# Two modulated layers with conv/gating mixer, pooling mixer and gated feed-forward

A Trainium2 kernel in Tile, and a series of changes to it. Each change is traced through the code, then its result is given.

The kernel keeps 256 tokens in two 128-row tiles and streams the projection weights from HBM in 512-wide blocks, each split by ScalarE and VectorE into a high and a low part that TensorE multiplies into PSUM banks. `chain`, `unit` and `pair` accumulate over the contraction. Generators in `self.bg` compute modulation columns and gates in the background, stepped by `tick` or forced by `finish`. Short follow-up work, such as transposing a product for the next matmul, is queued in `self.late` and traced by the next `after_unit`. Pools with fixed buffer counts hold every tile, PSUM is divided as 4 + 2 + 1 + 1 banks, and Tile derives the semaphores and slot waits from the traced reads and writes.

## The inputs

The reference program's inputs, by name, type and shape:

~~~text
x: float32 [1, 256, 2048]
c: float32 [1, 2048]
ada_w: float32 [2, 2048, 12288]
ada_b: float32 [2, 12288]
norm_mix_g: float32 [2, 2048]
norm_ffn_g: float32 [2, 2048]
ab_w_in: float32 [1, 2048, 4096]
a_conv_w: float32 [1, 31, 1024]
a_conv_b: float32 [1, 1024]
a_norm_g: float32 [1, 1024]
a_norm_b: float32 [1, 1024]
b_norm_g: float32 [1, 1024]
b_norm_b: float32 [1, 1024]
b_w_s: float32 [1, 8, 128, 128]
b_bias: float32 [1, 8, 128]
ab_w_out: float32 [1, 2048, 2048]
pool_w: float32 [1, 4, 512, 512]
pool_scale: float32 [1, 2048]
ffn_w1: float32 [2, 2048, 5632]
ffn_w3: float32 [2, 2048, 5632]
ffn_w2: float32 [2, 5632, 2048]
final_g: float32 [2048]
~~~

## The kernel

This version passes the check below.

~~~python
from contextlib import ExitStack
import concourse.bass as bass
import concourse.tile as tile
from concourse import mybir
from concourse.masks import make_identity
from concourse._compat import with_exitstack
F32 = mybir.dt.float32
F32R = mybir.dt.float32r
AF = mybir.ActivationFunctionType
ALU = mybir.AluOpType
PSUM = bass.MemoryType.PSUM
P = 128
D = 2048
KT = D // P
T = 256
NB = T // P
DFF = 5632
DH = D // 2
HT = DH // P
CW = 31
PADA = CW - 1
PADC = 16
EPS = 1e-6
RAW, HL = 5, 4
RATES = 1.0, 0.75, 0.5
WINDOWS = (2, 4, 8, 16)
SH1, SC1, G1, SH2, SC2, G2 = range(6)
class Trunk:
    def __init__(self, ctx, tc, ins, out):
        self.ctx, self.tc, self.nc = ctx, tc, tc.nc
        self.i, self.out = ins, out
        self.bg = []
        self.credit = 0.0
        self.late = []
        def pool(name, bufs, **kw):
            return ctx.enter_context(tc.tile_pool(name=name, bufs=bufs, **kw))
        self.cpool = pool("const", 1)
        self.xpool = pool("resid", 1)
        self.apool = pool("act", 1)
        self.rawp = pool("raw", RAW)
        self.hip = pool("whi", HL)
        self.lop = pool("wlo", HL)
        self.accp = pool("acc", 1)
        self.gp = pool("gate", 2)
        self.wk = pool("work", 2)
        self.mmp = pool("mmp", 4, space=PSUM)
        self.tpp = pool("tpp", 2, space=PSUM)
        self.adap = pool("adap", 1, space=PSUM)
        self.msp = pool("msp", 1, space=PSUM)
    def consts(self):
        nc, c = self.nc, self.cpool
        i = self.i
        stage = c.tile([P, P], F32, name="stage")
        nc.vector.memset(stage, 0.0)
        rows = {}
        r = 0
        def put(name, ap, n):
            nonlocal r
            nc.scalar.dma_start(out=stage[r : r + n, :], in_=ap)
            rows[name] = r
            r += n
        put("c", i["c"].rearrange("a (k p) -> (a k) p", p=P), KT)
        put("mix_g", i["norm_mix_g"].rearrange("l (k p) -> (l k) p", p=P), 2 * KT)
        put("ffn_g", i["norm_ffn_g"].rearrange("l (k p) -> (l k) p", p=P), 2 * KT)
        put("conv_b", i["a_conv_b"].rearrange("l (k p) -> (l k) p", p=P), HT)
        put("a_g", i["a_norm_g"].rearrange("l (k p) -> (l k) p", p=P), HT)
        put("a_b", i["a_norm_b"].rearrange("l (k p) -> (l k) p", p=P), HT)
        put("b_bias", i["b_bias"].rearrange("l h t -> (l h) t"), HT)
        self.x = []
        for b in range(NB):
            xb = self.xpool.tile([P, D], F32, name=f"x{b}")
            nc.sync.dma_start(out=xb, in_=i["x"][0, b * P : (b + 1) * P, :])
            self.x.append(xb)
        self.ident = c.tile([P, P], F32, name="ident")
        make_identity(nc, self.ident)
        self.ones = c.tile([P, P], F32, name="ones")
        nc.vector.memset(self.ones, 1.0)
        self.mhalf = c.tile([P, 1], F32, name="mhalf")
        nc.gpsimd.memset(self.mhalf, -0.5)
        self.pick = c.tile([P, 1], F32, name="pick")
        nc.gpsimd.memset(self.pick, 0.0)
        for j in range(4):
            nc.gpsimd.memset(self.pick[32 * j : 32 * j + 1, :], 1.0)
        ps = self.msp.tile([P, 512], F32, name="ps_c", tag="ms")
        nc.tensor.transpose(ps[:, :P], stage, self.ident)
        cols = c.tile([P, P], F32, name="cols")
        nc.vector.tensor_copy(cols, ps[:, :P])
        self.col = lambda name, k: cols[:, rows[name] + k : rows[name] + k + 1]
        self.cols = lambda name, k, n: cols[:, rows[name] + k : rows[name] + k + n]
        self.adab = c.tile([P, 2, 6 * KT], F32, name="adab")
        for l in range(2):
            st = self.wk.tile([P, P], F32, name="st_b", tag="t", bufs=3)
            nc.scalar.dma_start(out=st[: 6 * KT, :], in_=i["ada_b"][l].rearrange("(k p) -> k p", p=P))
            ps = self.msp.tile([P, 512], F32, name="ps_b", tag="ms")
            nc.tensor.transpose(ps[:, : 6 * KT], st[: 6 * KT, :], self.ident[: 6 * KT, : 6 * KT])
            nc.vector.tensor_copy(self.adab[:, l, :], ps[:, : 6 * KT])
        self.cond = c.tile([P, KT], F32, name="cond")
        nc.scalar.activation(self.cond, self.cols("c", 0, KT), AF.Silu)
    def bands(self, tiles):
        nc = self.nc
        self.band = {}
        for w, t in zip(WINDOWS, tiles):
            nc.gpsimd.memset(t[:, :3, :], 1.0 / w)
            for n in range(w - 1):
                nc.gpsimd.memset(t[:, 0, n : n + 1], 1.0 / (n + 1))
            for part, off in ((0, 0), (1, P), (2, 0)):
                nc.gpsimd.affine_select(
                    out=t[:, part, :], in_=t[:, part, :], compare_op=ALU.is_ge, fill=0.0,
                    base=w - 1 - off, pattern=[[-1, P]], channel_multiplier=1,
                )
                if part != 1:
                    nc.gpsimd.affine_select(
                        out=t[:, part, :], in_=t[:, part, :], compare_op=ALU.is_ge, fill=0.0,
                        base=0, pattern=[[1, P]], channel_multiplier=-1,
                    )
                    nc.gpsimd.tensor_tensor(t[:, part, :], t[:, part, :], self.ident, op=ALU.subtract)
            self.band[w] = t
            ps = self.msp.tile([P, P], F32, name="ps_bs", tag="ms")
            nc.tensor.matmul(ps, self.ones, t[:, 0, :], start=True, stop=True)
            nc.vector.tensor_copy(t[:, 3, :], ps)
    def load_rows(self, src):
        t = self.wk.tile([P, 512], F32, name="brow", tag="brow", bufs=1)
        self.nc.gpsimd.memset(t, 0.0)
        n = src.shape[0] // 512
        self.nc.sync.dma_start(out=t[0 : 32 * n : 32, :], in_=src.rearrange("(j n) -> j n", n=512))
        return t
    def split(self, raw, h):
        nc = self.nc
        hi = self.hip.tile([P, 2, 512], F32R, name="hi", tag="hi")
        lo = self.lop.tile([P, 2, 512], F32R, name="lo", tag="lo")
        part = raw[:, 2 * h : 2 * h + 2, :]
        nc.scalar.copy(hi, part)
        nc.vector.tensor_tensor(lo, part, hi.bitcast(F32), op=ALU.subtract)
        return hi, lo
    def load(self, w, row0, col0):
        raw = self.rawp.tile([P, 4, 512], F32, name="raw", tag="raw")
        self.nc.sync.dma_start(
            out=raw,
            in_=w[row0 : row0 + 512, col0 : col0 + 512].rearrange("(k p) n -> p k n", p=P),
        )
        return raw
    def unit(self, w, row0, col0, act, ps, first, last):
        raw = self.load(w, row0, col0)
        for h in range(2):
            hi, lo = self.split(raw, h)
            for b in range(NB):
                self.products(hi, lo, h, act, b, ps, first)
            for b in range(NB):
                self.products_lo(hi, lo, h, act, b, ps, last)
        self.after_unit()
    def products(self, hi, lo, h, act, b, ps, first):
        nc = self.nc
        for k in range(2):
            kk = 2 * h + k
            nc.tensor.matmul(ps[b], act[b][0][:, kk, :], hi[:, k, :], start=first and kk == 0, stop=False)
            nc.tensor.matmul(ps[b], act[b][1][:, kk, :], hi[:, k, :], start=False, stop=False)
    def products_lo(self, hi, lo, h, act, b, ps, last):
        for k in range(2):
            kk = 2 * h + k
            self.nc.tensor.matmul(
                ps[b], act[b][0][:, kk, :], lo[:, k, :], start=False, stop=last and kk == 3
            )
    def pair(self, w, cells, ps, first, last):
        parts = []
        for row0, col0, act in cells:
            raw = self.load(w, row0, col0)
            parts.append([self.split(raw, h) for h in range(2)])
        for b in range(NB):
            for u, (_, _, act) in enumerate(cells):
                for h in range(2):
                    hi, lo = parts[u][h]
                    self.products(hi, lo, h, act, b, ps, first and u == 0)
                    self.products_lo(hi, lo, h, act, b, ps, last and u == 1)
        self.after_unit()
        self.tick()
    def chain(self, w, cells, ps, head=False, tail=False):
        n, u = len(cells), 0
        while u < n:
            if (head and u == 0) or (tail and u == n - 2):
                self.pair(w, cells[u : u + 2], ps, u == 0, u + 2 == n)
                u += 2
            else:
                self.unit(w, *cells[u], ps, u == 0, u + 1 == n)
                u += 1
    def after_unit(self):
        late, self.late = self.late, []
        for f in late:
            f()
        self.tick()
    def banks(self):
        return [self.mmp.tile([P, 512], F32, name=f"mm{b}", tag="mm") for b in range(NB)]
    def tick(self):
        self.credit += self.rate
        while self.credit >= 1.0 and self.bg:
            self.credit -= 1.0
            self.step()
        if not self.bg:
            self.credit = 0.0
    def step(self):
        try:
            next(self.bg[0])
        except StopIteration:
            self.bg.pop(0)
            if self.bg:
                self.step()
    def finish(self, gens):
        while any(g in self.bg for g in gens):
            self.step()
        self.credit = 0.0
    def add(self, *gens):
        self.bg.extend(gens)
        return gens
    def mod(self, l, v, on_pe, then):
        nc = self.nc
        w = self.i["ada_w"][l]
        if on_pe:
            ps = self.adap.tile([P, 512], F32, name="ps_ada", tag="ada")
            for k in range(KT):
                raw = self.rawp.tile([P, 4, 512], F32, name="raw", tag="raw")
                nc.sync.dma_start(
                    out=raw.rearrange("p a n -> p (a n)"), in_=w[k * P : (k + 1) * P, v * D : (v + 1) * D]
                )
                for j in range(4):
                    nc.tensor.matmul(
                        ps[32 * j : 32 * j + 32, :], self.cond[:, k : k + 1].to_broadcast([P, 32]),
                        raw[:, j, :], start=k == 0, stop=k == KT - 1, skip_group_check=True,
                    )
                if k < KT - 1:
                    yield
        else:
            ps = None
            for hh in range(2):
                acc = self.accp.tile([P, DH], F32, name="acc", tag="acc")
                for _ in self.weighed(acc, l, v * D + DH * hh):
                    yield
                if ps is None:
                    ps = self.adap.tile([P, 512], F32, name="ps_ada", tag="ada")
                for j in range(2):
                    o = 32 * (2 * hh + j)
                    nc.tensor.matmul(
                        ps[o : o + 32, :], self.ones[:, :32], acc[:, 512 * j : 512 * j + 512],
                        start=True, stop=True, skip_group_check=True,
                    )
                if hh == 0:
                    yield
        rows = self.wk.tile([P, 512], F32, name="rows", tag="rows", bufs=1)
        nc.vector.tensor_tensor(
            rows, ps, self.load_rows(self.i["ada_b"][l, v * D : (v + 1) * D]), op=ALU.add
        )
        then(rows)
        yield
    def weighed(self, acc, l, col0):
        nc = self.nc
        for u in range(KT // 2):
            raw = self.rawp.tile([P, 4, 512], F32, name="raw", tag="raw")
            r2 = raw.rearrange("p (k a) n -> p k (a n)", k=2)
            nc.sync.dma_start(
                out=r2,
                in_=self.i["ada_w"][l, 2 * u * P : 2 * (u + 1) * P, col0 : col0 + DH].rearrange(
                    "(k p) n -> p k n", p=P
                ),
            )
            for j in range(2):
                k = 2 * u + j
                if k == 0:
                    nc.vector.tensor_scalar(acc, r2[:, j, :], self.cond[:, 0:1], None, op0=ALU.mult)
                else:
                    nc.vector.scalar_tensor_tensor(
                        acc, r2[:, j, :], self.cond[:, k : k + 1], acc, op0=ALU.mult, op1=ALU.add
                    )
            if u < KT // 2 - 1:
                yield
    def mod_full(self, l, v, dst, gname=None):
        for hh in range(2):
            acc = self.accp.tile([P, DH], F32, name="acc", tag="acc")
            for _ in self.weighed(acc, l, v * D + DH * hh):
                yield
            self.put_cols([(acc, self.ones[:, :1])], HT, l, v, HT * hh, dst, gname)
            yield
    def mod_cols(self, l, v, q, on_pe, dst, gname=None):
        nc = self.nc
        if on_pe:
            acc = self.adap.tile([P, 512], F32, name="ps_ada", tag="ada")
        else:
            acc = self.accp.tile([P, 2, 512], F32, name="accq", tag="acc")
        for u in range(4):
            raw = self.load(self.i["ada_w"][l], 512 * u, v * D + 512 * q)
            for j in range(4):
                k = 4 * u + j
                if on_pe:
                    nc.tensor.matmul(
                        acc[32 * j : 32 * j + 32, :], self.cond[:, k : k + 1].to_broadcast([P, 32]), raw[:, j, :],
                        start=u == 0, stop=u == 3, skip_group_check=True,
                    )
                elif k < 2:
                    nc.vector.tensor_scalar(
                        acc[:, k, :], raw[:, j, :], self.cond[:, k : k + 1], None, op0=ALU.mult
                    )
                else:
                    nc.vector.scalar_tensor_tensor(
                        acc[:, k % 2, :], raw[:, j, :], self.cond[:, k : k + 1], acc[:, k % 2, :],
                        op0=ALU.mult, op1=ALU.add,
                    )
            if u < 3:
                yield
        if on_pe:
            rows = self.wk.tile([P, 512], F32, name="rows", tag="rows", bufs=1)
            nc.scalar.copy(rows, acc)
            parts = [(rows, self.pick)]
        else:
            parts = [(acc[:, n, :], self.ones[:, :1]) for n in range(2)]
        self.put_cols(parts, 4, l, v, 4 * q, dst, gname)
        yield
    def put_cols(self, parts, n, l, v, k0, dst, gname):
        nc = self.nc
        ps = self.msp.tile([P, 512], F32, name="ps_col", tag="ms")
        for a in range(n):
            for u, (src, one) in enumerate(parts):
                nc.tensor.matmul(
                    ps[:, a : a + 1], src[:, P * a : P * a + P], one,
                    start=u == 0, stop=u == len(parts) - 1,
                )
        bias = self.adab[:, l, v * KT + k0 : v * KT + k0 + n]
        if gname is None:
            nc.vector.tensor_tensor(dst[:, k0 : k0 + n], ps[:, :n], bias, op=ALU.add)
        else:
            t = self.wk.tile([P, KT], F32, name="sc", tag="sc")
            nc.vector.tensor_tensor(t[:, :n], ps[:, :n], bias, op=ALU.add)
            nc.vector.scalar_tensor_tensor(
                dst[:, k0 : k0 + n], t[:, :n], 1.0, self.cols(gname, l * KT + k0, n),
                op0=ALU.add, op1=ALU.mult,
            )
    def to_bcast(self, rows, dst, n=4):
        nc = self.nc
        for j in range(n):
            ps = self.msp.tile([P, 512], F32, name="ps_bc", tag="ms")
            nc.tensor.matmul(ps, self.ident[:, 32 * j : 32 * j + 1].to_broadcast([P, P]), rows, start=True, stop=True)
            nc.scalar.copy(dst[:, 512 * j : 512 * j + 512], ps)
    def norm_cols(self, l, sc, sh, gname, sc_pe, sh_pe):
        self.gs = self.cpool.tile([P, KT], F32, name=f"gs{l}{sc}")
        self.sh = self.cpool.tile([P, KT], F32, name=f"sh{l}{sh}")
        self.parts = [
            self.add(
                self.mod_cols(l, sc, q, sc_pe, self.gs, gname), self.mod_cols(l, sh, q, sh_pe, self.sh)
            )
            for q in range(4)
        ]
    def bcast(self, l, v, on_pe, dst, times=None):
        def then(rows):
            if times is not None:
                self.nc.vector.tensor_tensor(rows, rows, self.load_rows(times), op=ALU.mult)
            self.to_bcast(rows, dst)
        return self.mod(l, v, on_pe, then)
    def sumsq(self, b, q):
        if q == 0:
            self.ss[b] = self.wk.tile([P, 4], F32, name="ss", tag=f"ss{b}")
        junk = self.wk.tile([P, 512], mybir.dt.bfloat16, name="junk", tag="junk", bufs=1)
        self.nc.scalar.activation(
            junk, self.x[b][:, 512 * q : 512 * q + 512], AF.Square, accum_out=self.ss[b][:, q : q + 1]
        )
    def rstd(self, b):
        nc = self.nc
        s = self.wk.tile([P, 1], F32, name="s", tag=f"s{b}")
        nc.vector.tensor_reduce(s, self.ss[b], axis=mybir.AxisListType.X, op=ALU.add)
        m = self.wk.tile([P, 1], F32, name="m", tag=f"m{b}")
        nc.vector.tensor_scalar(m, s, 1.0 / D, EPS, op0=ALU.mult, op1=ALU.add)
        r = self.wk.tile([P, 1], F32, name="r", tag=f"r{b}")
        nc.gpsimd.tensor_tensor(r, m, self.mhalf, op=ALU.pow)
        return r
    def transposed(self, b, q, r):
        nc = self.nc
        xr = self.wk.tile([P, 512], F32, name="xr", tag="t", bufs=3)
        nc.vector.tensor_scalar(xr, self.x[b][:, 512 * q : 512 * q + 512], r, None, op0=ALU.mult)
        ps = self.tpp.tile([P, 4, P], F32, name="tp", tag="tp")
        for a in range(4):
            nc.tensor.transpose(ps[:, a, :], xr[:, P * a : P * a + P], self.ident)
        return ps
    def act_tiles(self, b, q):
        hi = self.apool.tile([P, 4, P], F32R, name=f"ah{b}{q}")
        lo = self.apool.tile([P, 4, P], F32R, name=f"al{b}{q}")
        return hi, lo
    def split_act(self, src, hi, lo):
        self.nc.scalar.copy(hi, src)
        self.nc.vector.tensor_tensor(lo, src, hi.bitcast(F32), op=ALU.subtract)
    def scaled(self, src, q, b, gs, sh):
        nc = self.nc
        h = self.wk.tile([P, 4, P], F32, name="h32", tag="h32")
        for a in range(4):
            k = 4 * q + a
            nc.scalar.activation(
                h[:, a, :], src[:, a, :], AF.Identity, scale=gs[:, k : k + 1], bias=sh[:, k : k + 1]
            )
        hi, lo = self.act_tiles(b, q)
        self.split_act(h, hi, lo)
        return hi, lo
    def normed(self, gs, sh):
        act = [[None] * NB for _ in range(4)]
        for b in range(NB):
            r = self.rstd(b)
            for q in range(4):
                act[q][b] = self.scaled(self.transposed(b, q, r), q, b, gs, sh)
        return act
    def started(self, w_cols, xT, rate):
        for b in range(NB):
            r = self.rstd(b)
            for q in range(4):
                self.nc.scalar.copy(xT[b][q], self.transposed(b, q, r))
        self.rate = 0.0
        ps = [self.banks(), self.banks()]
        ps.append([self.tpp.tile([P, 512], F32, name=f"mt{b}", tag="tp") for b in range(NB)])
        act = []
        for q in range(4):
            self.finish(self.parts[q])
            act.append([self.scaled(xT[b][q], q, b, self.gs, self.sh) for b in range(NB)])
            for u, (w, col0) in enumerate(w_cols):
                self.unit(w, 512 * q, col0, act[q], ps[u], q == 0, q == 3)
        self.rate = rate
        return act, ps
    def to_act(self, src, hi, lo):
        nc = self.nc
        ps = self.tpp.tile([P, 4, P], F32, name="tp", tag="tp")
        for a in range(4):
            nc.tensor.transpose(ps[:, a, :], src[:, P * a : P * a + P], self.ident)
        nc.scalar.copy(hi, ps)
        nc.vector.tensor_tensor(lo, ps, hi.bitcast(F32), op=ALU.subtract)
    def residual(self, ps, g, q, b, squares):
        nc = self.nc
        t = self.wk.tile([P, 512], F32, name="gy", tag="t", bufs=3)
        xs = self.x[b][:, 512 * q : 512 * q + 512]
        nc.vector.tensor_tensor(t, ps, g[:, 512 * q : 512 * q + 512], op=ALU.mult)
        nc.vector.tensor_tensor(xs, xs, t, op=ALU.add)
        if squares:
            self.sumsq(b, q)
    def mixer_ab(self):
        nc, i = self.nc, self.i
        with ExitStack() as s:
            p = s.enter_context(self.tc.tile_pool(name="ab", bufs=1))
            aT = p.tile([P, HT, PADA + T], F32, name="aT")
            nc.gpsimd.memset(aT[:, :, :PADA], 0.0)
            wcT = p.tile([P, HT, P], F32, name="wcT")
            cw = p.tile([P, HT, 32], F32, name="cw")
            bgb = self.gp.tile([P, D], F32, name="bgb", tag="gate")
            bg, bb = bgb[:, :DH], bgb[:, DH:]
            raw = self.rawp.tile([P, 4, 512], F32, name="raw", tag="raw")
            ws = raw[:, :2, :].rearrange("p a (h s) -> p (a h) s", s=P)
            nc.sync.dma_start(out=ws, in_=i["b_w_s"][0].rearrange("h t s -> t h s"))
            cwr = raw[:, 2:, :].rearrange("p a n -> p (a n)")
            nc.sync.dma_start(out=cwr[:CW, :], in_=i["a_conv_w"][0])
            nc.gpsimd.affine_select(
                out=ws, in_=ws, compare_op=ALU.is_ge, fill=0.0, base=0,
                pattern=[[0, HT], [-1, P]], channel_multiplier=1,
            )
            for hh in range(2):
                ps = self.tpp.tile([P, 4, P], F32, name="tp", tag="tp")
                for a in range(4):
                    nc.tensor.transpose(ps[:, a, :], ws[:, 4 * hh + a, :], self.ident)
                nc.vector.tensor_copy(wcT[:, 4 * hh : 4 * hh + 4, :], ps)
                ps = self.tpp.tile([P, 4, P], F32, name="tp", tag="tp")
                for a in range(4):
                    k = 4 * hh + a
                    nc.tensor.transpose(ps[:, a, :CW], cwr[:CW, k * P : k * P + P], self.ident[:CW, :CW])
                nc.vector.tensor_copy(cw[:, 4 * hh : 4 * hh + 4, :CW], ps[:, :, :CW])
            self.to_bcast(self.load_rows(i["b_norm_g"][0]), bg, 2)
            self.to_bcast(self.load_rows(i["b_norm_b"][0]), bb, 2)
            w_in = i["ab_w_in"][0]
            xT = [
                p.tile([P, KT, P], F32, name=f"xT{b}", tag="co" if b else "v").rearrange("p (q a) t -> p q a t", a=4)
                for b in range(NB)
            ]
            act, held = self.started(
                [(w_in, 0), (w_in, DH), (w_in, 512)], [[xT[b][:, q] for q in range(4)] for b in range(NB)],
                RATES[0],
            )
            co = p.tile([P, HT, T], F32, name="co", tag="co")
            vv = p.tile([P, NB, DH], F32, name="vv", tag="v")
            v = [vv[:, b, :] for b in range(NB)]
            def proj(col0):
                ps = self.banks()
                self.chain(w_in, [(512 * q, col0, act[q]) for q in range(4)], ps)
                return ps
            def gated(q, pv, pg):
                for b in range(NB):
                    sg = self.wk.tile([P, 512], F32, name="sg", tag="s1")
                    nc.scalar.activation(sg, pg[b], AF.Sigmoid)
                    at = self.wk.tile([P, 512], F32, name="at", tag="hm")
                    nc.vector.tensor_tensor(at, sg, pv[b], op=ALU.mult)
                    def post(at=at, q=q, b=b):
                        ps = self.msp.tile([P, 4, P], F32, name="tp", tag="ms")
                        for a in range(4):
                            nc.tensor.transpose(ps[:, a, :], at[:, P * a : P * a + P], self.ident)
                        nc.scalar.copy(aT[:, 4 * q : 4 * q + 4, PADA + b * P : PADA + (b + 1) * P], ps)
                    self.late.append(post)
            gated(0, held[0], held[1])
            gated(1, held[2], proj(DH + 512))
            def conv():
                for t0 in range(0, HT, 2):
                    for j in range(CW):
                        for k in (t0, t0 + 1):
                            src = aT[:, k, j : j + T]
                            if j == 0:
                                nc.vector.tensor_scalar(
                                    co[:, k, :], src, cw[:, k, 0:1], self.col("conv_b", k),
                                    op0=ALU.mult, op1=ALU.add,
                                )
                            else:
                                nc.vector.scalar_tensor_tensor(
                                    co[:, k, :], src, cw[:, k, j : j + 1], co[:, k, :],
                                    op0=ALU.mult, op1=ALU.add,
                                )
            for q in range(2):
                pv = proj(D + DH + 512 * q)
                for b in range(NB):
                    nc.scalar.copy(v[b][:, 512 * q : 512 * q + 512], pv[b])
            for b in range(NB):
                st = self.wk.tile([P, 2, nc.vector.BN_STATS_DIM], F32, name="st", tag="st")
                for q in range(2):
                    nc.vector.bn_stats(out=st[:, q, :], in_=v[b][:, 512 * q : 512 * q + 512])
                mv = self.wk.tile([P, nc.vector.BN_AGGR_DIM], F32, name="mv", tag="mv")
                nc.vector.bn_aggr(out=mv, in_=st)
                m = self.wk.tile([P, 1], F32, name="m", tag=f"m{b}")
                nc.vector.tensor_scalar(m, mv[:, 1:2], EPS, None, op0=ALU.add)
                nc.gpsimd.tensor_tensor(m, m, self.mhalf, op=ALU.pow)
                nc.vector.tensor_scalar(v[b], v[b], mv[:, 0:1], m, op0=ALU.subtract, op1=ALU.mult)
                nc.vector.tensor_tensor(v[b], v[b], bg, op=ALU.mult)
                nc.vector.tensor_tensor(v[b], v[b], bb, op=ALU.add)
            def mix(b):
                for hh in range(2):
                    ps = self.tpp.tile([P, 4, P], F32, name="tp", tag="tp")
                    for a in range(4):
                        h = 4 * hh + a
                        nc.tensor.matmul(ps[:, a, :], wcT[:, h, :], v[b][:, h * P : h * P + P], start=True, stop=True)
                    for a in range(4):
                        h = 4 * hh + a
                        nc.scalar.activation(
                            v[b][:, h * P : h * P + P], ps[:, a, :], AF.Identity, bias=self.col("b_bias", h)
                        )
            self.late.append(lambda: [mix(b) for b in range(NB)])
            mixT = [[None] * NB for _ in range(4)]
            for q in range(2):
                pu = proj(D + 512 * q)
                for b in range(NB):
                    bo = self.wk.tile([P, 512], F32, name="bo", tag="hm")
                    nc.vector.tensor_tensor(bo, v[b][:, 512 * q : 512 * q + 512], pu[b], op=ALU.mult)
                    mixT[2 + q][b] = self.mix_tiles(b, 2 + q)
                    self.late.append(lambda bo=bo, t=mixT[2 + q][b]: self.to_act(bo, *t))
            w_out = i["ab_w_out"][0]
            def out_half(half):
                for n in range(4):
                    ps = self.banks()
                    self.chain(
                        w_out, [(512 * q, 512 * n, mixT[q]) for q in (2 * half, 2 * half + 1)], ps,
                        tail=half == 0 and n == 3,
                    )
                    for b in range(NB):
                        self.residual(ps[b], self.g1, n, b, half == 0)
            self.finish(self.gen_g1)
            out_half(1)
            conv()
            ms = self.msp.tile([P, T], F32, name="ps_ln", tag="ms")
            for k in range(HT):
                nc.tensor.matmul(ms, self.ones, co[:, k, :], start=k == 0, stop=k == HT - 1)
            mean = p.tile([P, T], F32, name="mean")
            nc.scalar.mul(mean, ms, 1.0 / DH)
            sq = p.tile([P, HT, T], F32, name="sq", tag="v")
            nc.vector.tensor_tensor(co, co, mean.unsqueeze(1).to_broadcast([P, HT, T]), op=ALU.subtract)
            for k in range(HT):
                nc.scalar.activation(sq[:, k, :], co[:, k, :], AF.Square)
            ms = self.msp.tile([P, NB], F32, name="ps_var", tag="ms")
            for b in range(NB):
                for k in range(HT):
                    nc.tensor.matmul(
                        ms[:, b : b + 1], sq[:, k, b * P : (b + 1) * P], self.ones[:, :1],
                        start=k == 0, stop=k == HT - 1,
                    )
            rv = p.tile([P, NB], F32, name="rv")
            nc.vector.tensor_scalar(rv, ms, 1.0 / DH, EPS, op0=ALU.mult, op1=ALU.add)
            nc.gpsimd.tensor_tensor(rv, rv, self.mhalf.to_broadcast([P, NB]), op=ALU.pow)
            rw = p.tile([P, NB, P], F32, name="rw")
            nc.vector.tensor_copy(rw, rv.unsqueeze(2).to_broadcast([P, NB, P]))
            ms = self.msp.tile([P, T], F32, name="ps_rstd", tag="ms")
            for b in range(NB):
                nc.tensor.matmul(ms[:, b * P : (b + 1) * P], rw[:, b, :], self.ident, start=True, stop=True)
            nc.vector.tensor_tensor(co, co, ms.unsqueeze(1).to_broadcast([P, HT, T]), op=ALU.mult)
            for k in range(HT):
                nc.scalar.activation(
                    co[:, k, :], co[:, k, :], AF.Silu, scale=self.col("a_g", k), bias=self.col("a_b", k)
                )
            for q in range(2):
                for b in range(NB):
                    hi, lo = self.mix_tiles(b, q)
                    self.split_act(co[:, 4 * q : 4 * q + 4, b * P : (b + 1) * P], hi, lo)
                    mixT[q][b] = (hi, lo)
            out_half(0)
    def mix_tiles(self, b, q):
        hi = self.apool.tile([P, 4, P], F32R, name=f"mh{b}{q}", tag=f"ah{b}{q}")
        lo = self.apool.tile([P, 4, P], F32R, name=f"ml{b}{q}", tag=f"al{b}{q}")
        return hi, lo
    def mixer_c(self, gs, sh):
        nc = self.nc
        r = [None] * NB
        for g in range(4):
            w = WINDOWS[g]
            fs = slice(512 * g, 512 * g + 512)
            band = self.band[w]
            h, act = [], []
            shs = self.wk.tile([P, KT], F32, name="shs", tag="shs")
            nc.vector.tensor_scalar(shs, sh, band[:, 3, P - 1 : P], None, op0=ALU.mult)
            for b in range(NB):
                if r[b] is None:
                    r[b] = self.rstd(b)
                t = self.wk.tile([P, 512], F32, name="xc", tag="xc", bufs=2)
                nc.vector.tensor_scalar(t, self.x[b][:, fs], r[b], None, op0=ALU.mult)
                h.append(t)
                ps = self.tpp.tile([P, 4, P], F32, name="tp", tag="tp")
                pl = self.wk.tile([P, 4, P], F32, name="h32", tag="h32")
                for a in range(4):
                    k = 4 * g + a
                    for s in range(b + 1):
                        nc.tensor.matmul(
                            ps[:, a, :], h[s][:, P * a : P * a + P],
                            band[:, 0 if b == 0 else 1 + s, :], start=s == 0, stop=s == b,
                        )
                    if b == 0:
                        nc.scalar.activation(pl[:, a, :], ps[:, a, :], AF.Copy, scale=gs[:, k : k + 1])
                        nc.vector.scalar_tensor_tensor(
                            pl[:, a, :], band[:, 3, :], sh[:, k : k + 1], pl[:, a, :],
                            op0=ALU.mult, op1=ALU.add,
                        )
                    else:
                        nc.scalar.activation(
                            pl[:, a, :], ps[:, a, :], AF.Identity,
                            scale=gs[:, k : k + 1], bias=shs[:, k : k + 1],
                        )
                hi, lo = self.mix_tiles(b, g)
                self.split_act(pl, hi, lo)
                act.append((hi, lo))
            ps = self.banks()
            self.unit(self.i["pool_w"][0, g], 0, 0, act, ps, True, True)
            for b in range(NB):
                self.residual(ps[b], self.g1, g, b, True)
    def ffn(self, p, l, started, gen_g2):
        nc, i = self.nc, self.i
        w1, w3, w2 = i["ffn_w1"][l], i["ffn_w3"][l], i["ffn_w2"][l]
        nch = DFF // 512
        groups = [range(a, min(a + 4, nch)) for a in range(0, nch, 4)]
        held = {}
        if started:
            xT = [
                [p.tile([P, 4, P], F32, name=f"xT{b}{q}", tag=f"hh{b}{q}") for q in range(4)]
                for b in range(NB)
            ]
            act, ps = self.started([(w1, 0), (w3, 0), (w1, 512)], xT, RATES[1])
            held = {(1, 0): ps[0], (3, 0): ps[1], (1, 1): ps[2]}
        else:
            act = self.normed(self.gs, self.sh)
        def up(which, n):
            if (which, n) in held:
                return held.pop((which, n))
            ps = self.banks()
            self.chain(
                w1 if which == 1 else w3, [(512 * q, 512 * n, act[q]) for q in range(4)], ps,
                head=which == 1 and n == 0,
            )
            return ps
        posts = []
        for gi, grp in enumerate(groups):
            hid = []
            for ci, n in enumerate(grp):
                p1 = up(1, n)
                if n == 1:
                    self.late = posts + self.late
                    posts = []
                s1 = []
                for b in range(NB):
                    t = self.wk.tile([P, 512], F32, name="s1", tag="s1")
                    nc.scalar.activation(t, p1[b], AF.Silu)
                    s1.append(t)
                p3 = up(3, n)
                pair = []
                for b in range(NB):
                    hm = self.wk.tile([P, 512], F32, name="hm", tag="hm")
                    nc.vector.tensor_tensor(hm, s1[b], p3[b], op=ALU.mult)
                    hi = p.tile([P, 4, P], F32R, name=f"hh{b}{ci}", tag=f"hh{b}{ci}")
                    lo = p.tile([P, 4, P], F32R, name=f"hl{b}{ci}", tag=f"hl{b}{ci}")
                    pair.append((hi, lo))
                    self.late.append(lambda hm=hm, hi=hi, lo=lo: self.to_act(hm, hi, lo))
                hid.append(pair)
                if held:
                    posts, self.late = self.late, []
            if gi == 0:
                self.finish(gen_g2)
            elif gi == 2 and l == 0:
                spare = "hh03", "hh13", "hl03", "hl13"
                self.bands([p.tile([P, 4, P], F32, name=f"band{t}", tag=t) for t in spare])
            for n in range(4):
                ps = self.banks()
                last = gi == len(groups) - 1
                self.chain(
                    w2, [(512 * m, 512 * n, hid[ci]) for ci, m in enumerate(grp)], ps,
                    tail=last and n == 3,
                )
                for b in range(NB):
                    self.residual(ps[b], self.g2, n, b, last)
                    if last and l == 1:
                        xs = self.x[b][:, 512 * n : 512 * n + 512]
                        nc.vector.tensor_tensor(xs, xs, self.fg[:, 512 * n : 512 * n + 512], op=ALU.mult)
    def gate(self):
        return self.gp.tile([P, D], F32, name="gate", tag="gate")
    def run(self):
        nc, i = self.nc, self.i
        self.ss = [None] * NB
        self.consts()
        for b in range(NB):
            for q in range(4):
                self.sumsq(b, q)
        self.norm_cols(0, SC1, SH1, "mix_g", True, False)
        mix_cols = (self.gs, self.sh, self.parts)
        self.g1 = self.gate()
        self.gen_g1 = self.add(self.bcast(0, G1, True, self.g1))
        self.norm_cols(0, SC2, SH2, "ffn_g", True, True)
        ffn_cols = (self.gs, self.sh, self.parts)
        self.gs, self.sh, self.parts = mix_cols
        self.mixer_ab()
        self.gs, self.sh, self.parts = ffn_cols
        self.g2 = self.gate()
        g2 = self.add(self.bcast(0, G2, False, self.g2))
        def cols(name):
            return self.cpool.tile([P, KT], F32, name=name)
        gs11, sh10, gs14, sh13 = cols("gs11"), cols("sh10"), cols("gs14"), cols("sh13")
        with ExitStack() as s:
            p = s.enter_context(self.tc.tile_pool(name="ffn", bufs=1))
            self.g1 = self.gate()
            nxt = self.add(
                self.mod_full(1, SC1, gs11, "mix_g"), self.mod_full(1, SH1, sh10),
                self.bcast(1, G1, False, self.g1, times=i["pool_scale"][0]),
                self.mod_full(1, SC2, gs14, "ffn_g"), self.mod_full(1, SH2, sh13),
            )
            self.ffn(p, 0, True, g2)
            self.finish(nxt)
            self.rate = 0.0
            self.mixer_c(gs11, sh10)
            self.gs, self.sh = gs14, sh13
            self.g2 = self.gate()
            g2 = self.add(self.bcast(1, G2, False, self.g2))
            self.fg = self.gate()
            self.to_bcast(self.load_rows(i["final_g"]), self.fg)
            self.rate = RATES[2]
            self.ffn(p, 1, False, g2)
        for b in range(NB):
            r = self.rstd(b)
            for q in range(2):
                sl = slice(DH * q, DH * q + DH)
                o = self.x[b][:, sl]
                nc.vector.tensor_scalar(o, o, r, None, op0=ALU.mult)
                (nc.sync if q == 0 else nc.scalar).dma_start(
                    out=self.out[0, b * P : (b + 1) * P, sl], in_=o
                )
@with_exitstack
def trunk_kernel(ctx: ExitStack, tc: tile.TileContext, ins, out):
    Trunk(ctx, tc, ins, out).run()
_INS = [
    "x", "c", "ada_w", "ada_b", "norm_mix_g", "norm_ffn_g", "ab_w_in", "a_conv_w", "a_conv_b",
    "a_norm_g", "a_norm_b", "b_norm_g", "b_norm_b", "b_w_s", "b_bias", "ab_w_out", "pool_w",
    "pool_scale", "ffn_w1", "ffn_w3", "ffn_w2", "final_g",
]
def kernel(**inputs):
    import numpy as _np
    import concourse.bacc as _bacc
    import concourse.tile as _tile
    from concourse import mybir as _mybir
    from concourse.bass_utils import run_bass_kernel_spmd as _run
    nc = _bacc.Bacc("TRN2", target_bir_lowering=False, num_devices=1)
    arrays, ins = {}, {}
    for name in _INS:
        a = _np.ascontiguousarray(inputs[name])
        arrays[f"in_{name}_dram"] = a
        ins[name] = nc.dram_tensor(
            f"in_{name}_dram", a.shape, _mybir.dt.from_np(a.dtype), kind="ExternalInput"
        ).ap()
    out = nc.dram_tensor("out_0_dram", (1, T, D), F32, kind="ExternalOutput").ap()
    with _tile.TileContext(nc) as tc:
        trunk_kernel(tc, ins, out)
    r = _run(nc, [arrays], core_ids=[0])
    return r.results[0]["out_0_dram"]
~~~

## The check

Each version is built for the chip and then run in the instruction-level simulator with its race detector on. The run must end, and the outputs must be finite and agree with the reference within bounds. A version can fail by a data race (a PSUM bank conflict among them), a semaphore race, a deadlock, NaN or inf, wrong values, a read of memory that it has not written, or a refusal by the build. The simulator fills memory that was never written with NaN and refuses most reads of bytes that still belong to an earlier tile. Tile gives a tile its slot at its first write; tiles of one tag take their slots in the order in which the code first writes them, while other ready work may be reordered; a deadlock over slots is found when the kernel is built.

## Change 1, to the kernel above

~~~diff
--- before.py
+++ after.py
@@ -485,13 +485,16 @@
                     at = self.wk.tile([P, 512], F32, name="at", tag="hm")
                     nc.vector.tensor_tensor(at, sg, pv[b], op=ALU.mult)
                     def post(at=at, q=q, b=b):
-                        ps = self.msp.tile([P, 4, P], F32, name="tp", tag="ms")
+                        ps = self.tpp.tile([P, 4, P], F32, name="tp", tag="tp")
                         for a in range(4):
                             nc.tensor.transpose(ps[:, a, :], at[:, P * a : P * a + P], self.ident)
                         nc.scalar.copy(aT[:, 4 * q : 4 * q + 4, PADA + b * P : PADA + (b + 1) * P], ps)
                     self.late.append(post)
             gated(0, held[0], held[1])
-            gated(1, held[2], proj(DH + 512))
+            posts, self.late = self.late, []
+            pg = proj(DH + 512)
+            gated(1, held[2], pg)
+            self.late = posts + self.late
             def conv():
                 for t0 in range(0, HT, 2):
                     for j in range(CW):
~~~

The posts of `gated` now transpose into a `tpp` tile instead of an `msp` tile, and the first call's posts are held back until after `gated(1, held[2], pg)`. Two things are to be checked: whether the slots of tags `hm` and `tp` can be freed in an order that lets every `at` and post proceed, and whether every block of `aT` is written before `conv` reads it.

`tpp` has 2 buffers. `started` writes `mt0` and `mt1` there under tag `tp`. They are `held[2]`, and `nc.vector.tensor_tensor(at, sg, pv[b], op=ALU.mult)` in `gated(1, held[2], pg)` reads them. Tag `hm` of `work` also has 2 buffers. The first `gated` fills both with its `at` tiles, whose readers are the transposes in its posts.

The second call's first `at` needs an `hm` slot, so a post of the first pair must run before it. That post's first transpose writes a `tp` tile and needs a `tp` slot. Both `tp` slots belong to `mt0` and `mt1`, and those are released by the multiplications into the second pair of `at` tiles, which wait for `hm`. Each tag stands at 2 of 2 and each waits for the other.

For `aT`, `self.late = posts + self.late` puts all four posts into the first `after_unit` of the next `proj`, ahead of `conv()`. The traced order covers every block, but the first post can never be placed, so the build ends in a deadlock.

Verdict: it deadlocks.

Result: the version deadlocked.

~~~text
DeadlockException: Deadlock detected!
Tile at_1241 (needed by I-1242, InstTensorTensor from kernel.py::486) is waiting for a slot of tag 'hm' of pool 'work' (bufs=2); all of that tag's slots are held by at_1071, at_1075.
Tile tp_1283 (needed by I-1284, InstMatmult from kernel.py::490) is waiting for a slot of tag 'tp' (without tag= or offset=, a tile's tag is its name) of pool 'tpp' (bufs=2); all of that tag's slots are held by mt0_298, mt1_299.
Tile brow_7259 (needed by I-7260, InstMemset from kernel.py::123) is waiting for a slot of tag 'brow' (without tag= or offset=, a tile's tag is its name) of pool 'work' (bufs=1); all of that tag's slots are held by brow_4653.
[cut]
~~~

## Change 2, to the kernel above

~~~diff
--- before.py
+++ after.py
@@ -96,11 +96,12 @@
             nc.vector.tensor_copy(self.adab[:, l, :], ps[:, : 6 * KT])
         self.cond = c.tile([P, KT], F32, name="cond")
         nc.scalar.activation(self.cond, self.cols("c", 0, KT), AF.Silu)
-    def bands(self, tiles):
-        nc = self.nc
-        self.band = {}
-        for w, t in zip(WINDOWS, tiles):
-            nc.gpsimd.memset(t[:, :3, :], 1.0 / w)
+    def bands(self):
+        nc = self.nc
+        self.band, self.bsum = {}, {}
+        for w in WINDOWS:
+            t = self.cpool.tile([P, 3, P], F32, name=f"band{w}")
+            nc.gpsimd.memset(t, 1.0 / w)
             for n in range(w - 1):
                 nc.gpsimd.memset(t[:, 0, n : n + 1], 1.0 / (n + 1))
             for part, off in ((0, 0), (1, P), (2, 0)):
@@ -115,9 +116,16 @@
                     )
                     nc.gpsimd.tensor_tensor(t[:, part, :], t[:, part, :], self.ident, op=ALU.subtract)
             self.band[w] = t
-            ps = self.msp.tile([P, P], F32, name="ps_bs", tag="ms")
-            nc.tensor.matmul(ps, self.ones, t[:, 0, :], start=True, stop=True)
-            nc.vector.tensor_copy(t[:, 3, :], ps)
+            ps = self.msp.tile([P, T], F32, name="ps_bs", tag="ms")
+            for b in range(NB):
+                for n in range(b + 1):
+                    nc.tensor.matmul(
+                        ps[:, b * P : (b + 1) * P], self.ones, t[:, 0 if b == 0 else 1 + n, :],
+                        start=n == 0, stop=n == b,
+                    )
+            m = self.cpool.tile([P, T], F32, name=f"bsum{w}")
+            nc.vector.tensor_copy(m, ps)
+            self.bsum[w] = m
     def load_rows(self, src):
         t = self.wk.tile([P, 512], F32, name="brow", tag="brow", bufs=1)
         self.nc.gpsimd.memset(t, 0.0)
@@ -485,13 +493,16 @@
                     at = self.wk.tile([P, 512], F32, name="at", tag="hm")
                     nc.vector.tensor_tensor(at, sg, pv[b], op=ALU.mult)
                     def post(at=at, q=q, b=b):
-                        ps = self.msp.tile([P, 4, P], F32, name="tp", tag="ms")
+                        ps = self.tpp.tile([P, 4, P], F32, name="tp", tag="tp")
                         for a in range(4):
                             nc.tensor.transpose(ps[:, a, :], at[:, P * a : P * a + P], self.ident)
                         nc.scalar.copy(aT[:, 4 * q : 4 * q + 4, PADA + b * P : PADA + (b + 1) * P], ps)
                     self.late.append(post)
             gated(0, held[0], held[1])
-            gated(1, held[2], proj(DH + 512))
+            posts, self.late = self.late, []
+            pg = proj(DH + 512)
+            gated(1, held[2], pg)
+            self.late = posts + self.late
             def conv():
                 for t0 in range(0, HT, 2):
                     for j in range(CW):
@@ -603,8 +614,6 @@
             fs = slice(512 * g, 512 * g + 512)
             band = self.band[w]
             h, act = [], []
-            shs = self.wk.tile([P, KT], F32, name="shs", tag="shs")
-            nc.vector.tensor_scalar(shs, sh, band[:, 3, P - 1 : P], None, op0=ALU.mult)
             for b in range(NB):
                 if r[b] is None:
                     r[b] = self.rstd(b)
@@ -620,17 +629,11 @@
                             ps[:, a, :], h[s][:, P * a : P * a + P],
                             band[:, 0 if b == 0 else 1 + s, :], start=s == 0, stop=s == b,
                         )
-                    if b == 0:
-                        nc.scalar.activation(pl[:, a, :], ps[:, a, :], AF.Copy, scale=gs[:, k : k + 1])
-                        nc.vector.scalar_tensor_tensor(
-                            pl[:, a, :], band[:, 3, :], sh[:, k : k + 1], pl[:, a, :],
-                            op0=ALU.mult, op1=ALU.add,
-                        )
-                    else:
-                        nc.scalar.activation(
-                            pl[:, a, :], ps[:, a, :], AF.Identity,
-                            scale=gs[:, k : k + 1], bias=shs[:, k : k + 1],
-                        )
+                    nc.scalar.activation(pl[:, a, :], ps[:, a, :], AF.Copy, scale=gs[:, k : k + 1])
+                    nc.vector.scalar_tensor_tensor(
+                        pl[:, a, :], self.bsum[w][:, b * P : (b + 1) * P], sh[:, k : k + 1], pl[:, a, :],
+                        op0=ALU.mult, op1=ALU.add,
+                    )
                 hi, lo = self.mix_tiles(b, g)
                 self.split_act(pl, hi, lo)
                 act.append((hi, lo))
@@ -689,9 +692,6 @@
                     posts, self.late = self.late, []
             if gi == 0:
                 self.finish(gen_g2)
-            elif gi == 2 and l == 0:
-                spare = "hh03", "hh13", "hl03", "hl13"
-                self.bands([p.tile([P, 4, P], F32, name=f"band{t}", tag=t) for t in spare])
             for n in range(4):
                 ps = self.banks()
                 last = gi == len(groups) - 1
@@ -719,6 +719,7 @@
         self.gen_g1 = self.add(self.bcast(0, G1, True, self.g1))
         self.norm_cols(0, SC2, SH2, "ffn_g", True, True)
         ffn_cols = (self.gs, self.sh, self.parts)
+        self.bands()
         self.gs, self.sh, self.parts = mix_cols
         self.mixer_ab()
         self.gs, self.sh, self.parts = ffn_cols
~~~

The bands and their column sums move into `const` tiles built before `mixer_ab`, and the `gated` posts move to `tpp` and are deferred past the second `gated`. Two things are to be checked: whether the added `cpool` tiles fit in SBUF beside the `ab` and `ffn` pools, and whether the `hm` and `tp` slots can be freed without each waiting for the other.

In `cpool` every name is its own tag. Four `band{w}` tiles take 3 × 128 × 4 = 1,536 bytes per partition each and four `bsum{w}` tiles 1,024 each, which adds 10 KiB to about 3.4. Open beside it are `resid` 16, `act` 32, `raw` 40, `whi` and `wlo` 32, `acc` 4, `gate` 16 and `work` nearly 28 KiB, about 181 in all.

The Trainium skill's SBUF page gives about 208 KiB usable, so about 27 remain. Pool `ab` needs `aT` 9,152, `wcT` 4,096, `cw` 1,024, tags `v` and `co` 8,192 each, `mean` and `rw` 1,024 each and `rv` 32 padded: 32,736 bytes, almost 32 KiB. It does not fit. `ffn`, 16 tags of 2 KiB, would not either.

The slots hold a second fault. The first posts need `tp`, held by `mt0` and `mt1`; those wait for the second pair of `at`, which needs `hm`, held for these posts. Slots are handed out by the scheduler on leaving the `TileContext`, so the missing room for `ab` is met first and the build refuses the kernel.

Verdict: the build refuses it.

Result: the version was refused by the build.

~~~text
ValueError: Not enough space for pool "ab" with 31.96875 kb per partition, max_allocated=0 in MemoryType.SB. There was 26.71875 kb per partition left
  Pool allocated at kernel.py:445
  line 783, in kernel: trunk_kernel(tc, ins, out)
~~~

## Change 3, to the kernel above

~~~diff
--- before.py
+++ after.py
@@ -96,11 +96,12 @@
             nc.vector.tensor_copy(self.adab[:, l, :], ps[:, : 6 * KT])
         self.cond = c.tile([P, KT], F32, name="cond")
         nc.scalar.activation(self.cond, self.cols("c", 0, KT), AF.Silu)
-    def bands(self, tiles):
-        nc = self.nc
-        self.band = {}
-        for w, t in zip(WINDOWS, tiles):
-            nc.gpsimd.memset(t[:, :3, :], 1.0 / w)
+    def bands(self):
+        nc = self.nc
+        self.band, self.bsum = {}, {}
+        for w in WINDOWS:
+            t = self.cpool.tile([P, 3, P], F32, name=f"band{w}")
+            nc.gpsimd.memset(t, 1.0 / w)
             for n in range(w - 1):
                 nc.gpsimd.memset(t[:, 0, n : n + 1], 1.0 / (n + 1))
             for part, off in ((0, 0), (1, P), (2, 0)):
@@ -115,9 +116,16 @@
                     )
                     nc.gpsimd.tensor_tensor(t[:, part, :], t[:, part, :], self.ident, op=ALU.subtract)
             self.band[w] = t
-            ps = self.msp.tile([P, P], F32, name="ps_bs", tag="ms")
-            nc.tensor.matmul(ps, self.ones, t[:, 0, :], start=True, stop=True)
-            nc.vector.tensor_copy(t[:, 3, :], ps)
+            ps = self.msp.tile([P, T], F32, name="ps_bs", tag="ms")
+            for b in range(NB):
+                for n in range(b + 1):
+                    nc.tensor.matmul(
+                        ps[:, b * P : (b + 1) * P], self.ones, t[:, 0 if b == 0 else 1 + n, :],
+                        start=n == 0, stop=n == b,
+                    )
+            m = self.cpool.tile([P, T], F32, name=f"bsum{w}")
+            nc.vector.tensor_copy(m, ps)
+            self.bsum[w] = m
     def load_rows(self, src):
         t = self.wk.tile([P, 512], F32, name="brow", tag="brow", bufs=1)
         self.nc.gpsimd.memset(t, 0.0)
@@ -603,8 +611,6 @@
             fs = slice(512 * g, 512 * g + 512)
             band = self.band[w]
             h, act = [], []
-            shs = self.wk.tile([P, KT], F32, name="shs", tag="shs")
-            nc.vector.tensor_scalar(shs, sh, band[:, 3, P - 1 : P], None, op0=ALU.mult)
             for b in range(NB):
                 if r[b] is None:
                     r[b] = self.rstd(b)
@@ -620,17 +626,11 @@
                             ps[:, a, :], h[s][:, P * a : P * a + P],
                             band[:, 0 if b == 0 else 1 + s, :], start=s == 0, stop=s == b,
                         )
-                    if b == 0:
-                        nc.scalar.activation(pl[:, a, :], ps[:, a, :], AF.Copy, scale=gs[:, k : k + 1])
-                        nc.vector.scalar_tensor_tensor(
-                            pl[:, a, :], band[:, 3, :], sh[:, k : k + 1], pl[:, a, :],
-                            op0=ALU.mult, op1=ALU.add,
-                        )
-                    else:
-                        nc.scalar.activation(
-                            pl[:, a, :], ps[:, a, :], AF.Identity,
-                            scale=gs[:, k : k + 1], bias=shs[:, k : k + 1],
-                        )
+                    nc.scalar.activation(pl[:, a, :], ps[:, a, :], AF.Copy, scale=gs[:, k : k + 1])
+                    nc.vector.scalar_tensor_tensor(
+                        pl[:, a, :], self.bsum[w][:, b * P : (b + 1) * P], sh[:, k : k + 1], pl[:, a, :],
+                        op0=ALU.mult, op1=ALU.add,
+                    )
                 hi, lo = self.mix_tiles(b, g)
                 self.split_act(pl, hi, lo)
                 act.append((hi, lo))
@@ -689,9 +689,6 @@
                     posts, self.late = self.late, []
             if gi == 0:
                 self.finish(gen_g2)
-            elif gi == 2 and l == 0:
-                spare = "hh03", "hh13", "hl03", "hl13"
-                self.bands([p.tile([P, 4, P], F32, name=f"band{t}", tag=t) for t in spare])
             for n in range(4):
                 ps = self.banks()
                 last = gi == len(groups) - 1
@@ -719,6 +716,7 @@
         self.gen_g1 = self.add(self.bcast(0, G1, True, self.g1))
         self.norm_cols(0, SC2, SH2, "ffn_g", True, True)
         ffn_cols = (self.gs, self.sh, self.parts)
+        self.bands()
         self.gs, self.sh, self.parts = mix_cols
         self.mixer_ab()
         self.gs, self.sh, self.parts = ffn_cols
~~~

The bands are built before `mixer_ab` in `const` tiles of their own, and `mixer_c` applies a stored column sum `bsum` to both row blocks. Two things are to be checked: whether `bsum` holds for each block the sum of the band parts that block's matmuls use, and whether the new `cpool` tiles fit in SBUF with every pool open at the same time.

`mixer_c` multiplies block 0 by `band[:, 0]` and block 1 by `band[:, 1]` and `band[:, 2]`. `bands` multiplies `self.ones` with part 0 into columns 0 to 127 of `ps_bs`, then with parts 1 and 2 into columns 128 to 255, starting at `n == 0` and stopping at `n == b`. The first group is complete before the second starts, and the tile is 1 KiB, within one bank. Each half of `bsum` is therefore the right column sum.

The four `band{w}` tiles are 1,536 bytes per partition and the four `bsum{w}` tiles 1,024, so `const` grows by 10 KiB to about 13.4. With `resid` 16, `act` 32, `raw` 40, `whi` and `wlo` 32, `acc` 4, `gate` 16 and `work` nearly 28, about 181 KiB is reserved out of the roughly 208 usable that the Trainium skill's SBUF page states.

About 27 KiB is left. `mixer_ab` opens `ab` with 9,152 + 4,096 + 1,024 + 2 × 8,192 + 2 × 1,024 + 32 = 32,736 bytes. The pool cannot be placed, and the build refuses the kernel.

Verdict: the build refuses it.

Result: the version was refused by the build.

~~~text
ValueError: Not enough space for pool "ab" with 31.96875 kb per partition, max_allocated=0 in MemoryType.SB. There was 26.71875 kb per partition left
  Pool allocated at kernel.py:445
  line 780, in kernel: trunk_kernel(tc, ins, out)
~~~

## Change 4, to the kernel above

~~~diff
--- before.py
+++ after.py
@@ -491,7 +491,10 @@
                         nc.scalar.copy(aT[:, 4 * q : 4 * q + 4, PADA + b * P : PADA + (b + 1) * P], ps)
                     self.late.append(post)
             gated(0, held[0], held[1])
-            gated(1, held[2], proj(DH + 512))
+            posts, self.late = self.late, []
+            pg = proj(DH + 512)
+            gated(1, held[2], pg)
+            self.late = posts + self.late
             def conv():
                 for t0 in range(0, HT, 2):
                     for j in range(CW):
~~~

The posts of the first `gated` are set aside while `proj(DH + 512)` and the second `gated` are traced, then put back at the front of `self.late`. Two things are to be checked: whether the second call's `at` tiles can get `hm` slots when the posts that read the first pair are traced later, and whether all of `aT` is written before `conv` reads it.

The first `gated` fills both `hm` slots, and its posts, set aside, are traced after the second call's `at` writes. Tile gives slots at the first write and may place other ready work ahead of a waiting instruction. A first-pair post needs its own `at`, `self.ident`, an `aT` range and the one slot of tag `ms`. The preceding `ms` tile is a `ps_col`, which VectorE reads inside `put_cols`, so that slot comes free. The transposes of the first post then run although the third `at` waits, and they release one `hm` slot; the second post releases the other. The `ms` order is both first-pair posts, then both second-pair posts, so none of the first two waits for a later `at`. `mt0` and `mt1` keep `tp` meanwhile, which these posts do not use.

`posts + self.late` holds four posts, traced in the first `after_unit` of `proj(D + DH + 512 * q)`. They write rows 0 to 7 of `aT` at columns 30 to 157 and 158 to 285, and the memset fills 0 to 29. `conv()` reads columns 0 to 285 and is called later, so Tile orders its reads behind all of these.

Verdict: it passes the check.

Result: the version passed the check.

## Change 5, to the kernel above

~~~diff
--- before.py
+++ after.py
@@ -485,7 +485,7 @@
                     at = self.wk.tile([P, 512], F32, name="at", tag="hm")
                     nc.vector.tensor_tensor(at, sg, pv[b], op=ALU.mult)
                     def post(at=at, q=q, b=b):
-                        ps = self.msp.tile([P, 4, P], F32, name="tp", tag="ms")
+                        ps = self.tpp.tile([P, 4, P], F32, name="tp", tag="tp")
                         for a in range(4):
                             nc.tensor.transpose(ps[:, a, :], at[:, P * a : P * a + P], self.ident)
                         nc.scalar.copy(aT[:, 4 * q : 4 * q + 4, PADA + b * P : PADA + (b + 1) * P], ps)
~~~

The posts of `gated` now transpose into a `tpp` tile of tag `tp` instead of an `msp` tile of tag `ms`. Two things are to be checked: whether a `tp` slot can become free for the first posts while `held[2]` awaits its reader, and whether the second call's `at` tiles can get `hm` slots from the first pair.

`tpp` has 2 buffers, and in `started` the first matmuls of the third column block give them to `mt0` and `mt1`. They come back as `held[2]`, and the last reader of each is `nc.vector.tensor_tensor(at, sg, pv[b], op=ALU.mult)` in `gated(1, held[2], proj(DH + 512))`. The first `gated`'s posts are traced earlier, in the first `after_unit` of that `proj`, and each begins with a transpose into a new `tp` tile. With 2 of 2 slots held, the first post waits until the second `gated` has read an `mt` tile.

That read writes an `at` tile of tag `hm`, which has 2 buffers in `work`. Both hold the first call's `at` tiles, and each of those is released after its post's four transposes. So the third `at` waits for a post of the first pair.

The circle is closed: the post waits for a `tp` slot, the `tp` slot for the multiplication into the third `at`, that multiplication for an `hm` slot, and the `hm` slot for the post. Work placed ahead frees neither tag, and the build finds a deadlock.

Verdict: it deadlocks.

Result: the version deadlocked.

~~~text
DeadlockException: Deadlock detected!
Tile tp_1113 (needed by I-1114, InstMatmult from kernel.py::490) is waiting for a slot of tag 'tp' (without tag= or offset=, a tile's tag is its name) of pool 'tpp' (bufs=2); all of that tag's slots are held by mt0_298, mt1_299.
Tile at_1253 (needed by I-1254, InstTensorTensor from kernel.py::486) is waiting for a slot of tag 'hm' of pool 'work' (bufs=2); all of that tag's slots are held by at_1071, at_1075.
Tile brow_7259 (needed by I-7260, InstMemset from kernel.py::123) is waiting for a slot of tag 'brow' (without tag= or offset=, a tile's tag is its name) of pool 'work' (bufs=1); all of that tag's slots are held by brow_4653.
[cut]
~~~
